# A change to a kernel

A Trainium2 kernel in raw Bass. Each change is traced through the code before it is run; then its result is given, and at the end why.

## The inputs

From the reference program:

~~~python
D_MODEL = 1024
BATCH = 1
SEQ = 128
DEPTH = 2
DEC_BATCH = 1
DEC_SEQ = 256
PAST_LEN = 128
GRID_W = 64
ROPE_BASE = 10000.0
EPS = 1e-6
Q_BLOCK = 128
MLA_HEADS = 8
MLA_NOPE = 64
MLA_ROPE = 32
MLA_V = 64
MLA_Q_RANK = 384
MLA_KV_RANK = 256
GQA_HEADS = 8
GQA_KV_HEADS = 2
GQA_DIM = 64
DIFF_HEADS = 4
DIFF_DIM = 64
DIFF_V = 2 * DIFF_DIM
N_EXPERTS = 16
EXPERT_FF = 1024
CAPACITY_FACTOR = 2
N_BRANCH = 3
IN_SIZES = (MLA_Q_RANK, MLA_KV_RANK, MLA_ROPE,
            GQA_HEADS * GQA_DIM, GQA_KV_HEADS * GQA_DIM, GQA_KV_HEADS * GQA_DIM,
            DIFF_HEADS * 2 * DIFF_DIM, DIFF_HEADS * 2 * DIFF_DIM, DIFF_HEADS * DIFF_V,
            D_MODEL, D_MODEL, D_MODEL)
IN_COLS = sum(IN_SIZES)
kernel_name = 'hybrid_diffusion_mla_gqa_diffattn_ec_step'
~~~

The reference program's inputs, by name, type and shape:

~~~text
x_prompt: float32 [1, 128, 1024]
x_sample: float32 [1, 256, 1024]
cache_mla_ckv: float32 [1, 2, 128, 256]
cache_mla_kpe: float32 [1, 2, 128, 32]
cache_gqa_k: float32 [1, 2, 128, 2, 64]
cache_gqa_v: float32 [1, 2, 128, 2, 64]
cache_diff_k: float32 [1, 2, 128, 4, 128]
cache_diff_v: float32 [1, 2, 128, 4, 128]
c: float32 [1, 1024]
c_ctx: float32 [1024]
w_ada: float32 [2, 1024, 6144]
b_ada: float32 [2, 6144]
norm1: float32 [2, 1024]
norm2: float32 [2, 1024]
w_in: float32 [2, 1024, 6048]
mla_q_norm: float32 [2, 384]
mla_kv_norm: float32 [2, 256]
mla_w_uq: float32 [2, 384, 768]
mla_w_uk: float32 [2, 256, 8, 64]
mla_w_uv: float32 [2, 256, 8, 64]
gqa_q_norm: float32 [2, 64]
gqa_k_norm: float32 [2, 64]
diff_lam_q1: float32 [2, 64]
diff_lam_k1: float32 [2, 64]
diff_lam_q2: float32 [2, 64]
diff_lam_k2: float32 [2, 64]
diff_subln: float32 [2, 128]
w_br_mla: float32 [2, 512, 1024]
w_br_gqa: float32 [2, 512, 1024]
w_br_diff: float32 [2, 512, 1024]
w_out: float32 [2, 1024, 1024]
w_router: float32 [2, 1024, 16]
w_gate: float32 [2, 16, 1024, 1024]
w_up: float32 [2, 16, 1024, 1024]
w_down: float32 [2, 16, 1024, 1024]
final_norm: float32 [1024]
~~~

## The kernel

This version passes the check below. Parts that the changes do not touch are left out, as marked.

~~~python
from contextlib import ExitStack
import math
import numpy as np
import concourse.bass as bass
from concourse import mybir
F32 = mybir.dt.float32
ALU = mybir.AluOpType
ACT = mybir.ActivationFunctionType
AX = mybir.AxisListType.X
P = 128
D = 1024
KC = D // P
DEPTH = 2
NT = 3
TOK = NT * P
# ... lines 16 to 19 left out
NE, FF = 16, 1024
CAP_S, CAP_P = 32, 16
CAP = CAP_S + CAP_P
XW = 64
ATT = 2976
SLOTS = 8
SLOT = 2048
# ... lines 27 to 30 left out
EXP_UNITS = 12
ALL_EXP = NE * EXP_UNITS
GE = 4
NG = NE // GE
BF = 512
ZA_W, ZG_W, ZD_W = 672, 768, 1536
# ... lines 37 to 41 left out
C_COS = C_ONE + P
# ... lines 43 to 50 left out
def constants(w):
# ... lines 52 to 56 left out
    at = C_COS
    tables = []
    for width in (64, 32):
        half = width // 4
        freqs = (np.float32(10000.0) ** (-np.arange(half, dtype=np.float32) / np.float32(half))).astype(np.float32)
# ... lines 62 to 72 left out
    for layer in range(DEPTH):
        c[:, C_LAM + 2 * layer] = lam_init(layer)
        c[:, C_LAM + 2 * layer + 1] = 1.0 - lam_init(layer)
        at = C_COLS + 64 * layer
        for name, n in (("norm1", KC), ("norm2", KC), ("b_ada", 6 * KC)):
            c[:, at:at + n] = np.asarray(w[name])[layer].reshape(n, P).transpose(1, 0)
# ... lines 79 to 81 left out
    c[:, C_COND:C_COND + KC] = np.asarray(w["c_ctx"]).reshape(KC, P).transpose(1, 0)
    c[:, C_COND + KC:C_W] = np.asarray(w["c"]).reshape(KC, P).transpose(1, 0)
# ... lines 84 to 87 left out
    def at(self, layer, n):
        return layer * self.per + (n + self.base)
# ... lines 90 to 95 left out
for _j, (_kind, _) in enumerate(JOBS):
    MAPS += [(_j, m) for m in range(1 if _kind == "mla" else 2)]
    OUTS += [(_j, m) for m in range(2 if _kind == "gqa" else 1)]
MAP_AT = {jm: n for n, jm in enumerate(MAPS)}
OUT_AT = {jm: n for n, jm in enumerate(OUTS)}
# ... lines 101 to 135 left out
USERS = [("c0", t, h) for t in range(NT) for h in range(2)]
# ... lines 137 to 148 left out
USER_AT = {u: n for n, u in enumerate(USERS)}
# ... lines 150 to 159 left out
def user_banks():
    fill_of = {u: (i, len(FILL[i]) - k) for i in range(NJ) for k, u in enumerate(FILL[i])}
    bank, before, latest, holder = [], [], {6: -2, 7: -1}, {}
    for n, user in enumerate(USERS):
# ... lines 164 to 168 left out
        bank.append(b)
        before.append(holder.get(b))
        latest[b], holder[b] = n, n
    return bank, before
# ... lines 173 to 183 left out
for _u in range(4):
    PLAN += [("ada", 0, 2 * _u), ("c0", _u), ("ada", 0, 2 * _u + 1)] if _u == 0 else \
        [("ada", 0, 2 * _u), ("ada", 0, 2 * _u + 1), ("c0", _u)]
# ... lines 187 to 194 left out
UNIT = {u: n for n, u in enumerate(PLAN)}
def placed(extra):
    place, order, uses, loads, last = {}, [], [0] * (SLOTS + extra), [0] * (SLOTS + extra), {}
    def put(layer, units, slots):
        loads[slots[0]] += 1
        for unit, slot in zip(units, slots):
            place[layer, unit] = slot, slots[0], loads[slots[0]], uses[slot] + 1
        order.append((layer, units, slots, [uses[slot] for slot in slots]))
        for slot in slots:
            uses[slot] += 1
            last[slot] = len(order)
    for layer in range(DEPTH):
# ... lines 207 to 209 left out
        whole = body.index(("ada", 1, KC - 1))
        turn = [n % SLOTS for n in range(whole)] + [4]
        turn += [(5, 0, 1, 2, 4, 3)[n % RING] for n in range(len(body) - len(turn))]
        for unit, n in zip(body, turn):
            put(layer, [unit], [ring[n]])
        at = [place[layer, u][0] for u in body[-RING:]]
# ... lines 216 to 222 stand in the diff
        else:
            turn = sooner + [11] + later + last_open
        for slot in (sooner + later if layer + 1 < DEPTH else turn) + turn:
            of, unit = ahead.pop(0) if ahead else (layer, experts.pop(0))
            put(of, [unit], [slot])
        once_more = turn if layer + 1 < DEPTH else []
# ... lines 229 to 231 left out
        for slot in once_more:
            put(layer, [experts.pop(0)], [slot])
        n = 0
        while experts:
            slots = turn[n % len(turn)]
            n += 1
            for part in [slots] if len(experts) > 12 else [[slot] for slot in slots[:len(experts)]]:
# ... lines 239 to 244 stand in the diff
        return 2 * ZA_W
    if kind in ("c1", "c2"):
        return 2 * 768
    if kind == "uq":
        return 768 * (2 if unit[1] == 0 else 1)
    return SLOT
def packed_attention(w):
    out = np.zeros((DEPTH, ATT_UNITS, P, SLOT), np.float32)
    w_ada = w["w_ada"].reshape(DEPTH, KC, P, 3, SLOT)
    w_in = w["w_in"].reshape(DEPTH, KC, P, -1).transpose(0, 2, 1, 3)
    w_uq = w["mla_w_uq"].reshape(DEPTH, QR // P, P, -1).transpose(0, 2, 1, 3)
    w_br = [w[f"w_br_{n}"].reshape(DEPTH, 4, P, D).transpose(0, 2, 1, 3) for n in ("mla", "gqa", "diff")]
    w_out = w["w_out"].reshape(DEPTH, KC, P, D).transpose(0, 2, 1, 3)
    for n, unit in enumerate(PLAN):
        kind, u = unit[0], unit[1]
        two = slice(2 * u, 2 * u + 2)
        if kind == "ada":
            part = w_ada[:, unit[2], :, u]
        elif kind in ("scale2", "gain2"):
            c = 1024 * (kind == "gain2")
            part = w_ada[:, two, :, 2, c:c + 1024].transpose(0, 2, 1, 3)
        elif kind == "c0":
            part = w_in[:, :, two, 0:ZA_W]
        elif kind == "c1":
            part = w_in[:, :, two, ZA_W:ZA_W + ZG_W]
        elif kind == "c2":
            c = ZA_W + ZG_W + 768 * (u // 4)
            part = w_in[:, :, 2 * (u % 4):2 * (u % 4) + 2, c:c + 768]
        elif kind == "uq":
            part = w_uq[:, :, two]
        elif kind.startswith("gate"):
            c = ATT + D * int(kind[4]) + 256 * u
            part = w_in[:, :, :, c:c + 256]
        elif kind.startswith("br"):
# ... lines 279 to 281 left out
        part = part.reshape(DEPTH, P, -1)
        out[:, n, :, 0:part.shape[2]] = part
    first = w["w_ada"][0].reshape(KC, P, 6, KC, P)[:, :, 0:2]
    for k in range(KC):
        out[0, UNIT["ada", 0, k]] = first[:, :, :, k].transpose(1, 0, 2, 3).reshape(P, SLOT)
    return out.reshape(DEPTH, ATT_UNITS * P, SLOT)
def packed_experts(w):
    parts = [w[n].reshape(DEPTH, NE, 4, 2, P, D).transpose(0, 1, 2, 4, 3, 5) for n in ("w_gate", "w_up", "w_down")]
    units = np.stack(parts, 2).reshape(DEPTH, ALL_EXP, P, SLOT)
    out = np.zeros((DEPTH, ALL_EXP, P * SLOT), np.float32)
    for layer, group, _, _ in placed(EXTRAS)[1]:
# ... lines 293 to 298 stand in the diff
def packed_vectors(w):
    out = np.zeros((DEPTH, P, VEC_W), np.float32)
    def put(at, x):
        out[:, :, at:at + x.shape[-1]] = x
        return at + x.shape[-1]
    at = 0
    for name in ("mla_q_norm", "mla_kv_norm", "gqa_q_norm", "gqa_k_norm", "diff_lam_q1", "diff_lam_q2", "diff_lam_k1",
                 "diff_lam_k2"):
        at = put(at, w[name][:, None, :])
    at = put(at, w["w_router"].reshape(DEPTH, KC, P, NE).transpose(0, 2, 1, 3).reshape(DEPTH, P, KC * NE))
    put(at, w["diff_subln"][:, :, None])
    at = VECS["cached"]
    for name in ("mla_ckv", "mla_kpe", "gqa_k", "gqa_v", "diff_k", "diff_v"):
        at = put(at, w["cache_" + name][0].reshape(DEPTH, P, -1))
    for name in ("mla_w_uk", "mla_w_uv"):
        at = put(at, w[name].reshape(DEPTH, 2, P, 512).transpose(0, 2, 1, 3).reshape(DEPTH, P, 1024))
    assert at == VECS["bias"]
    for j in range(4):
        for s in range(2):
            out[:, 32 * j + s, at:at + BF] = w["b_ada"][:, 2048 + BF * j:2048 + BF * j + BF]
            out[:, 32 * j + s, at + BF:at + BF + 256] = w["b_ada"][:, 5120 + 256 * j:5120 + 256 * j + 256]
# ... lines 320 to 324 left out
def backbone(nc, a):
    ctx = ExitStack()
    with ctx:
        arena = ctx.enter_context(nc.sbuf_tensor("arena", [P, 36800], F32))
        ring = ctx.enter_context(nc.sbuf_tensor("ring", [P, SLOTS, SLOT], F32))
        PS = ctx.enter_context(nc.psum_tensor("banks", [P, 8, BF], F32))
        def at(start, *shape):
            n = int(np.prod(shape))
            v = arena[:, start:start + n]
            names = "abcd"[:len(shape)]
            if len(shape) == 1:
                return v
            return v.rearrange(f"p ({' '.join(names)}) -> p {' '.join(names)}",
                               **{x: s for x, s in zip(names, shape)})
        hT = at(0, KC, TOK)
        XN = at(3072, NT, D)
        MG = at(3072, KC, TOK)
# ... lines 342 to 358 left out
        XN2 = at(9696, NT, D)
# ... lines 360 to 363 left out
        TMP = at(14816, 2, BF)
        SQG = at(3072, NT, 640)
        G1 = at(12768, 2, D)
# ... lines 367 to 373 left out
        YS = [at(5120, D), at(0, D)]
        AC = at(14816, BF)
        AT = at(15328, 4, P)
        DD = at(8192, NT, GE, CAP_S)
        DGT = [at(8576, TOK), at(8960, TOK)]
        AFT = at(8576, TOK)[0:NE]
        G2 = at(33760, BF)
        WK = at(8960, TOK)[0:NE]
        SN = at(14336, TOK)[0:NE]
        XG = at(12768, KC * GE * CAP + XW - CAP)
        AFF = at(9344, NT, NE)
# ... lines 385 to 390 stand in the diff
        X = at(28128, NT, D)
        GNQ = at(31200, QR)
        GNK = at(31584, KVR)
        GGQ = at(31840, 64)
        GGK = at(31904, 64)
        GNS, VEC, CTX, UKVS = at(31200, 768), at(34688 + C_W, 385), at(26080, 1568), at(15840, SLOT)
        ROW1 = at(31968, BF)
        ROW2 = at(32480, 256)
        ROW0 = at(33248, BF)
# ... lines 400 to 445 left out
        def columns(slot, q, h):
            c = TOK * q + HALF * h
            return slots[slot][:, 0:1536].rearrange("p (k n) -> p k n", k=2)[:, :, c:c + HALF]
# ... lines 449 to 452 left out
        def column_terms(units, f, q):
            b11, b12 = ([columns(units[u], q, h) for u in range(2)] for h in range(2))
            b21, b22 = ([columns(units[u], q, h) for u in range(2, 4)] for h in range(2))
# ... lines 456 to 458 left out
        def blocks(slot):
            w = slots[slot].rearrange("p (k n) -> p k n", k=KC)
            return w[:, 0:4, 0:P], w[:, 4:8, 0:P], w[:, 0:4, P:2 * P], w[:, 4:8, P:2 * P]
        def sem(name, per=0, base=0):
            return Signal(ctx.enter_context(nc.semaphore(name)), per, base)
        slots = [ring[:, i] for i in range(SLOTS)] + [at(c, SLOT) for c in EXTRA]
        assert len(EXTRA) == EXTRAS
        filled = [sem(f"filled{i}") for i in range(len(slots))]
        used = [sem(f"used{i}") for i in range(len(slots))]
        place, order = placed(EXTRAS)
        def span(group):
            if len(group) == 1:
                return slots[group[0]]
            if group[0] < SLOTS:
                return ring[:, group[0]:group[0] + 2].rearrange("p s n -> p (s n)")
            first, second = (EXTRA[i - SLOTS] for i in group)
            assert second == first + SLOT
            return at(first, 2 * SLOT)
        def held(g, e, c):
            first = c * GE * CAP + e * CAP
            return XG[:, first:first + XW]
# ... lines 480 to 505 left out
        sqd_ok, recd_ok, rootd_ok, ot2_ok = sem("sqd_ok", 4), sem("recd_ok", 1), sem("rootd_ok", 1), sem("ot2_ok", 1)
        sums_ok, gate_ok, tokens_ok = sem("sums_ok", 11), sem("gate_ok", 11), sem("tokens_ok", 3)
        tiles_ok, two_ok = sem("tiles_ok", 2), sem("two_ok", 6)
        rows_out, gain_out, g1_in, g2_in = sem("rows_out", 32), sem("gain_out", 64), sem("g1_in", 16), sem("g2_in", 64)
        x1_half, x1_ok, silu_ok = sem("x1_half", NT), sem("x1_ok", NT), sem("silu_ok", NE)
        shift_mm, shift_ok = sem("shift_mm", 2), sem("shift_ok", 2)
# ... lines 512 to 518 stand in the diff
        dgt_mm, dgt_ok = sem("dgt_mm", NG), sem("dgt_ok", NG)
        gu_mm = sem("gu_mm", 2 * NE)
        sig_ok, ac_ok, at_mm, at_ok = sem("sig_ok", NE), sem("ac_ok", NE, 1), sem("at_mm", NE, 1), sem("at_ok", NE)
        y_mm, y_ok = sem("y_mm", NE), sem("y_ok", NE, 1)
        comb_mm, comb_ok = sem("comb_mm", 6 * NG, 1), sem("comb_ok", 6 * NG, 1)
        dve_chain, pool_chain = sem("dve_chain", DVE_LINKS), sem("pool_chain", POOL_LINKS)
        yp_ok, gain_ok, prompt_ok = sem("yp_ok", 1), sem("gain_ok"), sem("prompt_ok")
# ... lines 526 to 529 left out
        def gather_prompt_bank(g, c):
            w = GE * CAP_P
# ... lines 532 to 542 left out
        def _(sp):
            sp.dma_start(CST[:, C_SEL:C_W], a["constants"][:, C_SEL:C_W]).then_inc(cond_in.s, 16)
            sp.dma_start(X[:, 0], a["x_prompt"].rearrange("b p d -> (b p) d")).then_inc(x_in[0].s, 16)
# ... lines 546 to 555 left out
            for of, units, group, taken in order:
                if units is None:
                    l, waiting = l + 1, dict(ready)
                    continue
                unit = units[0]
                if unit == ("c0", 0) and l == 0:
                    sp.dma_start(CST[:, 0:C_SEL], a["constants"][:, 0:C_SEL]).then_inc(const_in.s, 16)
                    for t in range(1, NT):
                        sp.dma_start(X[:, t], a["x_sample"].rearrange("b (t p) d -> t p (b d)", p=P)[t - 1])\
                            .then_inc(x_in[t].s, 16)
                for i, use in zip(group, taken):
                    if use:
                        sp.wait_ge(used[i].s, use)
                    if i in waiting and (unit[0] in ("expert", "gain2") or of > l):
                        apart(sp)
                        for signal, count in waiting.pop(i):
                            sp.wait_ge(signal.s, signal.at(l, count))
                i = group[0]
                if unit[0] == "expert":
# ... lines 575 to 580 stand in the diff
                    if unit in (("c0", 3), ("c1", 3)):
                        if l and unit[0] == "c0":
                            sp.wait_ge(comb_mm.s, comb_mm.at(l, 0))
                        for name, dst in (("norms", GNS), ("small", VEC), ("cached", CTX)) if unit[0] == "c0" else \
                                (("keyval", UKVS), ("bias", BR)):
                            c = VECS[name]
                            sp.dma_start(dst, a["w_vec"][l, :, c:c + dst.shape[1]]).then_inc(late_in.s, 16)
            sp.dma_start(FNG, a["final_norm"].rearrange("(o n) -> o n", o=1).to_broadcast([P, D]))\
              .then_inc(fn_in.s, 16)
            sp.wait_ge(prompt_ok.s, 1)
            sp.dma_start(a["y_prompt"].rearrange("b p d -> (b p) d"), XN[:, 0]).then_inc(y_out.s, 16)
            for t in range(1, NT):
                sp.wait_ge(xn_ok.s, xn_ok.at(DEPTH, t))
                sp.dma_start(a["y_sample"].rearrange("b (t p) d -> t p (b d)", p=P)[t - 1], XN[:, t])\
                  .then_inc(y_out.s, 16)
            sp.wait_ge(y_out.s, 16 * NT)
            sp.wait_ge(stored_a.s, 32 * DEPTH)
            sp.wait_ge(stored_g.s, 32 * DEPTH)
            sp.wait_ge(stored_d.s, 32 * DEPTH)
        @block.gpsimd
        def _(pool):
# ... lines 602 to 606 left out
            def rotate(l, z, heads, width, t):
                c0 = C_COS + 192 * t + (0 if width == 64 else 128)
                half = width // 4
                cos = CST[:, c0:c0 + width].rearrange("p (o n) -> p o n", o=1).to_broadcast([P, heads, width])
                sin = CST[:, c0 + width:c0 + 2 * width].rearrange("p (x h n) -> p x h n", x=2, h=2)
# ... lines 612 to 615 left out
                for h in range(2):
                    for x in range(2):
                        src = z[:, :, (2 * x + 1 - h) * half:(2 * x + 2 - h) * half]
                        sx = sin[:, x, h, :].rearrange("p (o n) -> p o n", o=1).to_broadcast([P, heads, half])
# ... lines 620 to 622 left out
            def tile_sums(l, sums):
                if sums is TS:
# ... lines 625 to 631 left out
            def column_sums(l, f, q):
                if f == GQA:
                    pool.wait_ge(user_mm.s, user_mm.at(l, USER_AT["c1", 0, 1] + 1))
                elif f:
                    pool.wait_ge(user_mm.s, user_mm.at(l, USER_AT["two", 0, q, M4] + 1))
                elif q:
                    pool.wait_ge(score_mm.s, score_mm.at(l, MAP_AT[7, 0] + 1))
                units = [place[l, second_unit(f, u)] for u in range(4)]
                for i, first, load, _ in units:
                    pool.wait_ge(filled[first].s, 16 * load)
                b11, b12, b21, b22, (t1, t2, t3, t4) = column_terms([i for i, _, _, _ in units], f, q)
# ... lines 643 to 658 left out
            def weight_sums(l, b, u):
                s1, s2, s4 = SUMS[sums_place(b, u)]
                i, first, load, _ = place[l, (f"gate{b}", u)]
                if (b, u) == (1, 0):
                    pool.wait_ge(user_mm.s, user_mm.at(l, USER_AT["two", 1, 1, M4] + 1))
                elif gate_count(b, u) == 1:
                    pool.wait_ge(mod_t.s, mod_t.at(l, 1))
                elif (b, u) == (0, 2):
                    pool.wait_ge(tr_mm.s, tr_mm.at(l, 3))
                    pool.wait_ge(stored_a.s, stored_a.at(l, 32))
                elif (b, u) == (1, 1):
# ... lines 670 to 675 left out
                pool.wait_ge(filled[first].s, 16 * load)
# ... lines 677 to 682 left out
            for l in range(DEPTH):
                links[0] = 0
                pool.wait_ge(user_act.s, user_act.at(l, evacuated(USER_AT["c0", 2, 1])))
# ... lines 686 to 756 left out
                for h in range(2):
                    pool.dma_start(a["gate_rows"][l, 0, :, BF * h:BF * h + BF], ROW1[32 * h:32 * h + 2])\
# ... lines 759 to 770 left out
                pool.dma_start(G1.rearrange("p s n -> p (s n)"), rows[l, 0].to_broadcast([P, 2 * D])).then_inc(g1_in.s, 16)
# ... lines 772 to 778 left out
                for h in range(2):
                    for s, lo, hi in ((1, 0, CAP_S), (0, CAP_S, CAP)):
                        row = rows[l, 1][:, D * s + BF * h:D * s + BF * h + BF]
                        pool.dma_start(G2[64 * h + lo:64 * h + hi], row.to_broadcast([hi - lo, BF])).then_inc(g2_in.s, 16)
# ... lines 783 to 788 left out
        def _(act):
# ... lines 790 to 809 left out
            def user(l, key, write):
                n = USER_AT[key]
                act.wait_ge(user_mm.s, user_mm.at(l, n + 1))
                write(PS[:, 2 * key[1] + key[2] if l == 0 and key[0] == "c0" else BANK[n]]).then_inc(user_act.s, 1)
# ... lines 814 to 817 left out
            def first_row(k):
# ... lines 819 to 821 left out
                half = slice(256 * (k % 2), 256 * (k % 2) + 256)
                nc.scalar.copy(ROW0[:, half], PS[:, 6, half]).then_inc(mod_row.s, 1)
# ... lines 824 to 831 left out
            def exps(l, j):
                kind, _ = JOBS[j]
                for m in range(1 if kind == "mla" else 2):
# ... lines 835 to 840 left out
                    for r, (lo, hi, bank, c) in enumerate(((0, 384, 0, 0), (384, 512, 0, 384), (512, 896, 1, 0))):
                        ins = nc.scalar.activation(PB[:, b, lo:hi], PS[:, 2 * m + bank, c:c + hi - lo], ACT.Exp,
# ... lines 843 to 899 left out
            for l in range(DEPTH):
# ... lines 901 to 918 left out
                for t in range(NT):
# ... lines 920 to 924 left out
                    act.wait_ge(user_act.s, user_act.at(l, evacuated(USER_AT["c0", t, 1])))
# ... lines 926 to 1036 left out
        def _(dve):
# ... lines 1038 to 1194 left out
            def product(l, key):
# ... lines 1196 to 1201 left out
                if key[0] == "two":
                    z, c = (ZG, TOK * u) if b == GQA else (ZD, 768 * b + TOK * u)
                    first, second = z[:, 1, c:c + TOK], z[:, 2, c:c + TOK]
                else:
                    first, second = ((MG[:, 2 * u], MG[:, 2 * u + 1]), (SG1[:, 0], SG1[:, 1]),
                                     (SG2[:, 2 * u], SG2[:, 2 * u + 1]))[b]
                if m == M2:
                    dve.wait_ge(user_act.s, user_act.at(l, evacuated(USER_AT[key[0], b, u, M1])))
                    ins = nc.vector.tensor_tensor(first[:, 0:HALF], ps, PM1, ALU.add)
                elif m == M6:
                    link(nc.vector.tensor_tensor(PU2, ps, PM1, ALU.add), l)
                    ins = nc.vector.tensor_tensor(PM1, PU2, PM5, ALU.add)
                elif m == M3:
                    dve.wait_ge(user_dve.s, user_dve.at(l, evacuated(USER_AT[key[0], b, u, M6])))
                    ins = nc.vector.tensor_tensor(first[:, HALF:TOK], ps, PM1, ALU.add)
                elif m == M7:
# ... lines 1218 to 1264 left out
            for l in range(DEPTH):
# ... lines 1266 to 1299 left out
                for i in range(NJ + 1):
# ... lines 1301 to 1316 left out
                    for key in FILL[i]:
# ... lines 1318 to 1321 left out
                        elif key[0] == "square":
                            mean_square(l, key[1])
                        elif key[0] in ("br0", "br1"):
                            branch(l, key)
                        elif key[0] in ("ada", "adat"):
# ... lines 1327 to 1356 left out
                def gain_rows():
                    dve.wait_ge(gain_mm.s, gain_mm.at(l, 1))
                    nc.vector.tensor_tensor(ROW0[:, 0:256], PS[:, 5 if ahead else 4, 0:256], BR[:, BF:BF + 256], ALU.add)\
# ... lines 1360 to 1365 left out
                def residual(i):
                    t = LATE[i]
                    for h in range(2):
                        n = USER_AT["out", t, h]
                        dve.wait_ge(user_mm.s, user_mm.at(l, n + 1))
                        x = X[:, t, BF * h:BF * h + BF]
                        nc.vector.scalar_tensor_tensor(out=TMP[:, h], in0=PS[:, BANK[n]], scalar=0.5,
                                                       in1=G1[:, min(t, 1), BF * h:BF * h + BF], op0=ALU.mult,
# ... lines 1374 to 1379 left out
                    if i == 2:
                        positions_out(0)
                        dispatch_part(0, 1, 2).then_inc(early_ok.s, 1)
# ... lines 1383 to 1385 left out
                    nc.vector.tensor_scalar(r, ST[:, t:t + 1], 1.0 / D, EPS, ALU.mult, ALU.add)\
# ... lines 1387 to 1392 left out
                def affinities(i):
                    t0, nt = STREAMS[i][0], len(STREAMS[i])
                    dve.wait_ge(router_mm.s, router_mm.at(l, i + 1))
# ... lines 1396 to 1428 left out
                def dispatch_part(g, t0, nt):
                    pos = POS[:, t0:t0 + nt, GE * g:GE * g + GE].rearrange("p t (e o) -> p t e o", o=1)\
                        .to_broadcast([P, nt, GE, CAP_S])
                    iota = IOTA.rearrange("p (o q s) -> p o q s", o=1, q=1).to_broadcast([P, nt, GE, CAP_S])
# ... lines 1433 to 1439 left out
                nc.vector.memset(XG[:, KC * GE * CAP:], 0.0).then_inc(pad_ok.s, 1)
# ... lines 1441 to 1445 left out
                def gather_out(g):
                    for c in range(1, KC, 2):
                        dve.wait_ge(gather_mm.s, gather_mm.in_group(l, g, gathered(g, c)))
                        held_c = XG[:, c * GE * CAP:(c + 1) * GE * CAP].rearrange("p (e s) -> p e s", e=GE)
                        if g:
                            nc.vector.tensor_scalar(held_c[:, :, 0:CAP_S],
                                                    gather_sample_bank(g, c).rearrange("p (e s) -> p e s", e=GE),
                                                    AA[:, 1, 1, c:c + 1], MODC[:, 1, 24 + c:25 + c], ALU.mult, ALU.add)
                        nc.vector.tensor_scalar(held_c[:, :, CAP_S:CAP],
                                                gather_prompt_bank(g, c).rearrange("p (e s) -> p e s", e=GE),
                                                AA[:, 1, 0, c:c + 1], MODC[:, 0, 24 + c:25 + c], ALU.mult, ALU.add)\
                            .then_inc(gather_dve.s, 1)
                def gates(g):
                    aff = AFF[:, :, GE * g:GE * g + GE].rearrange("p t (e o) -> p t e o", o=1)\
                        .to_broadcast([P, NT, GE, CAP_S])
                    if g == 0:
                        dve.wait_ge(early_ok.s, early_ok.at(l, 1))
                    dve.wait_ge(disp_ok.s, disp_ok.in_group(l, g, 1))
# ... lines 1464 to 1470 stand in the diff
                dve.wait_ge(g2_in.s, g2_in.at(l, 64))
                for g in range(NG):
                    for e in range(GE):
                        dve.wait_ge(sig_ok.s, sig_ok.in_group(l, g, e + 1))
                        nc.vector.tensor_tensor(AC, PS[:, e % 2], AC, ALU.mult).then_inc(silu_ok.s, 1)
# ... lines 1476 to 1481 stand in the diff
                        if e + 1 == GE and g + 1 < NG:
                            gather_out(g + 1)
                            gates(g + 1)
                        dve.wait_ge(y_mm.s, y_mm.in_group(l, g, e + 1))
                        if e == 0:
                            dve.wait_ge(comb_mm.s, comb_mm.in_group(l, g, 0))
                        for y, s, lo, hi in ((YS[1], 0, CAP_S, CAP), (YS[0], 1, 0, CAP_S)):
                            if (g, e, s) == (NG - 1, GE - 1, 1):
                                ins.then_inc(yp_ok.s, 1)
                            for h in range(2):
                                ins = nc.vector.tensor_tensor(y[32 * e:32 * e + hi - lo, BF * h:BF * h + BF],
                                                              PS[64 * h + lo:64 * h + hi, 5],
                                                              G2[64 * h + lo:64 * h + hi], ALU.mult)
                        ins.then_inc(y_ok.s, 1)
                    def add(n):
                        t, h = n // 2, n % 2
                        x = X[:, t, BF * h:BF * h + BF]
# ... lines 1499 to 1523 left out
        def _(pe):
            def arrived(l, *unit):
                i, first, load, _ = place[l, unit]
                pe.wait_ge(filled[first].s, 16 * load)
                return i
# ... lines 1529 to 1533 left out
            def user_bank(l, key):
                n = USER_AT[key]
                m = BEFORE[n]
                if m is not None and (l or USERS[m][0] != "c0"):
# ... lines 1538 to 1557 left out
            def router(l, n):
# ... lines 1559 to 1561 left out
                bank, col = 0, NE * max(t - 1, 0)
                for k in range(KC):
                    ins = pe.matmul(PS[:, bank, col:col + NE], H2[:, k], WA[:, min(t, 1), k],
# ... lines 1565 to 1567 left out
                if n:
                    ins.then_inc(router_mm.s, 1)
            def affinity_turn(l, i):
                pe.wait_ge(aff_ok.s, aff_ok.at(l, i + 1))
                for n, t in enumerate(STREAMS[i]):
# ... lines 1573 to 1575 left out
            def position_turn(l, i):
                pe.wait_ge(pos_ok.s, pos_ok.at(l, i + 1))
                apart(pe)
                for n, t in enumerate(STREAMS[i]):
                    ins = turn(PS[:, 0, 64 + NE * n:64 + NE * n + NE], SN[:, P * t:P * t + P], NE)
                ins.then_inc(pos_t.s, 1)
            def ada_block(l, i, k, ps):
                n = arrived(l, "ada", i, k)
                for j in range(4):
                    ins = pe.matmul(ps[32 * j:32 * j + 32], SC[:, k], slots[n][:, BF * j:BF * j + BF],
# ... lines 1586 to 1597 left out
            def first_rows(k):
                n = arrived(0, "ada", 0, k)
                if k >= 2:
                    pe.wait_ge(mod_row.s, k - 1)
                half = slice(256 * (k % 2), 256 * (k % 2) + 256)
                for i in range(2):
                    for j in range(4):
                        b = 2 * j + i
                        ins = pe.matmul(PS[32 * j:32 * j + 32, 6, half], SC[:, b], slots[n][:, 256 * b:256 * b + 256],
# ... lines 1607 to 1611 left out
            def first_cols(k):
                pe.wait_ge(mod_row.s, k + 1)
                for i in range(2):
                    c0 = 256 * (k % 2) + P * i
                    ins = pe.matmul(PS[:, 7, 4 * k + 2 * i:4 * k + 2 * i + 2], ROW0[:, c0:c0 + P], SEL, start=True, stop=True)
# ... lines 1617 to 1619 left out
            def first_project(k, t):
# ... lines 1621 to 1626 left out
                n = arrived(0, "c0", k // 2)
                for h in range(2):
                    c0 = (k % 2) * ZA_W + 336 * h
                    ins = pe.matmul(PS[:, 2 * t + h, 0:336], hT[:, k, P * t:P * t + P], slots[n][:, c0:c0 + 336],
# ... lines 1631 to 1637 left out
                elif k % 2 and t == NT - 1:
                    ins.then_inc(used[n].s, 1)
            def half_ada(l, kind, ps, k):
                n = arrived(l, kind, k // 2)
                for j in range(4):
                    c0 = 1024 * (k % 2) + 256 * j
                    ins = pe.matmul(ps[32 * j:32 * j + 32, 0:256], SC[:, k], slots[n][:, c0:c0 + 256],
# ... lines 1645 to 1649 left out
                elif k % 2:
# ... lines 1651 to 1656 left out
            def project(l, key, units, stride, width, col, t, last):
                ps = user_bank(l, key)
                for k in range(KC):
                    if key[0] == "c0" and key[2] == 0:
# ... lines 1661 to 1664 left out
                    if k % 2 == 0:
                        n = arrived(l, *units[k // 2])
                    c0 = (k % 2) * stride + col
                    ins = pe.matmul(ps[:, 0:width], hT[:, k, P * t:P * t + P], slots[n][:, c0:c0 + width],
# ... lines 1669 to 1676 left out
            def gate(l, b, c):
                ps = user_bank(l, (f"gate{b}", c))
                n = arrived(l, f"gate{b}", c // 2)
                w = slots[n].rearrange("p (k n) -> p k n", k=KC)
# ... lines 1681 to 1688 left out
            def product(l, key):
                b, u, m = key[1:]
                ps = user_bank(l, key)
                n = arrived(l, f"gate{b}", u)
# ... lines 1693 to 1698 left out
                lhs, rhs = {M5: (s1, T1), M1: (a11, b11), M2: (a12, b21), M6: (s2, T2), M3: (s4, b22), M7: (s3, T3),
                            M4: (a22, T4)}[m]
                for k in range(4):
                    ins = pe.matmul(ps[:, 0:HALF], lhs[:, k], rhs[:, k], start=k == 0, stop=k == 3)
# ... lines 1703 to 1707 left out
            def two(l, key):
                f, q, m = key[1:]
                ps = user_bank(l, key)
                units = [arrived(l, *second_unit(f, u)) for u in range(4)]
# ... lines 1712 to 1715 left out
                b11, _, b21, b22, sums = column_terms(units, f, q)
# ... lines 1717 to 1719 left out
                lhs, rhs = {M5: (s1, t1), M1: (a11, b11), M2: (a12, b21), M6: (s2, t2), M3: (s4, b22), M7: (s3, t3),
                            M4: (a22, t4)}[m]
                done = {M1: units[0:2], M3: units[2:4]}.get(m) if q else None
                for k in range(4):
                    ins = pe.matmul(ps[:, 0:HALF], lhs[:, k], rhs[k], start=k == 0, stop=k == 3)
                    if k == 0:
                        settle(ins)
                    if done and k == 1:
                        ins.then_inc(used[done[0]].s, 1)
                ins.then_inc(user_mm.s, 1)
                if done:
                    owed.append(done[1])
# ... lines 1732 to 1735 left out
            def branch(l, b, c):
                ps = user_bank(l, (f"br{b}", c))
                n = arrived(l, f"br{b}", c // 4)
# ... lines 1739 to 1743 left out
                w = slots[n].rearrange("p (k n) -> p k n", k=4)
# ... lines 1745 to 1753 left out
            def borrow(l, i, key):
                b = BANK[USER_AT[key]]
                if b < 6 and BEFORE[USER_AT[key]] is None:
                    if i + 1 == NJ:
                        done = (pt_act, pt_dve)[b - 4]
                        pe.wait_ge(done.s, done.at(l, OUT_AT[i - 1, 0] + 1))
                    elif b == 4:
# ... lines 1761 to 1763 left out
            def fill(l, key):
# ... lines 1765 to 1768 left out
                elif kind == "c2":
                    half, q = key[1] // 6, key[1] % 2
                    project(l, key, [("c2", 4 * half + u) for u in range(4)], 768, 384, 384 * q, 0, False)
                elif kind == "two":
# ... lines 1773 to 1793 left out
            def prep(l, j):
# ... lines 1795 to 1810 left out
                elif kind == "gqa":
                    if i == 0:
                        pe.wait_ge(gq_ok.s, gq_ok.at(l, 1))
                        for kt, src in enumerate((ZG[:, 0, G_K:G_K + 128], CTX_GK, ZG[:, 1, G_K:G_K + 128],
# ... lines 1815 to 1820 left out
                else:
# ... lines 1822 to 1824 left out
                    for kt, src in enumerate((ZD[:, 0, k0:k0 + P], CTX_DK[:, P * i:P * i + P], ZD[:, 1, k0:k0 + P],
# ... lines 1826 to 1830 left out
            def scores(l, j):
# ... lines 1832 to 1849 left out
                for bank, c0, t0, k0, k1 in ((0, 0, P, P, NKEY), (0, 384, 0, 0, P), (1, 0, 2 * P, P, NKEY)):
                    for m in range(2):
                        r = slice(64 * m, 64 * m + 64)
                        ins = settle(pe.matmul(PS[:, 2 * m + bank, c0:c0 + k1 - k0], q[r, t0:t0 + P], k[r, k0:k1],
                                               start=True, stop=True))
                        if bank == 1:
                            ins.then_inc(score_mm.s, 1)
            def turn_probs(l, j):
                for m in range(2 if JOBS[j][0] == "gqa" else 1):
                    n = OUT_AT[j, m]
                    pe.wait_ge(prob_ok.s, prob_ok.at(l, n + 1))
                    first, second = turn_banks(n)
                    for b in (first, second):
                        at_b = last_on(j, b)
                        if at_b is not None:
                            freed = user_dve if by_dve(USERS[at_b]) else user_act
                            pe.wait_ge(freed.s, freed.at(l, evacuated(at_b)))
                    if first == 4 and j + 1 < NJ:
                        pe.wait_ge(prep_act.s, prep_act.at(l, j + 2))
                        pe.wait_ge(prep_dve.s, prep_dve.at(l, key_preps(j + 1)))
                    elif first == 4:
# ... lines 1871 to 1873 left out
                    settle(turn(PS[:, first, 0:P], p[:, 384:512]))
                    for q, at_q in enumerate((0, 512)):
                        turn(PS[:, first, P * (q + 1):P * (q + 2)], p[:, at_q:at_q + P])
                    for kt in range(1, 3):
                        for q, at_q in enumerate((0, 512)):
# ... lines 1879 to 1881 left out
            def values(l, j):
# ... lines 1883 to 1890 left out
                for r, (job, m) in enumerate(values_of(j)):
# ... lines 1892 to 1894 left out
                    elif kind == "gqa":
# ... lines 1896 to 1910 left out
            for free in (router_mm, at_mm, comb_mm):
                pe.sem_inc(free.s, 1)
            pe.wait_ge(cond_ok.s, 1)
            for l in range(DEPTH):
# ... lines 1915 to 1934 left out
                else:
                    norm_turn(l, 0)
                    units = [("c0", u) for u in range(4)]
                    for t in range(NT):
                        for h in range(2):
                            project(l, ("c0", t, h), units, ZA_W, 336, 336 * h, t, (t, h) == (2, 1))
# ... lines 1941 to 1952 left out
                for c in range(2):
                    k0 = Z_KV + P * c
                    for kt, src in enumerate((ZA[:, 0, k0:k0 + P], CTX_CKV[:, P * c:P * c + P], ZA[:, 1, k0:k0 + P],
# ... lines 1956 to 1959 left out
                for kt, src in enumerate((ZA[:, 0, Z_PE:Z_PE + ROPE], CTX_KPE, KPR[:, 0], KPR[:, 1])):
# ... lines 1961 to 1963 left out
                for t in range(NT):
                    for h in range(2):
                        ps = user_bank(l, ("q", t, h))
                        for k in range(3):
                            n = arrived(l, "uq", k // 2)
                            c0 = (k % 2) * 768 + 384 * h
                            ins = pe.matmul(ps[:, 0:384], CQT[:, k, P * t:P * t + P],
                                            slots[n][:, c0:c0 + 384], start=k == 0, stop=k == 2)
# ... lines 1972 to 2016 left out
                def next_ada(first, last):
                    if l + 1 < DEPTH:
                        for k in range(first, last):
# ... lines 2020 to 2022 left out
                def gain(first, last):
                    for k in range(first, last):
# ... lines 2025 to 2032 left out
                def out(ps, t, h, k):
                    n = arrived(l, "wout", k // 2)
                    c0 = (k % 2) * D + BF * h
                    ins = pe.matmul(ps, MG[:, k, P * t:P * t + P], slots[n][:, c0:c0 + BF], start=k == 0,
# ... lines 2037 to 2064 left out
                def gather_sample(g, c):
                    if c < 2:
# ... lines 2067 to 2070 left out
                        else:
                            pe.wait_ge(early_ok.s, early_ok.at(l, 1))
                            pe.wait_ge(xn_t.s, xn_t.at(l, 2))
                    elif g:
# ... lines 2075 to 2084 left out
                def gates_turn(g):
                    pe.wait_ge(gated_ok.s, gated_ok.in_group(l, g, 1))
                    pe.wait_ge(gather_act.s, gather_act.in_group(l, g, 4))
                    if g:
                        pe.wait_ge(comb_ok.s, comb_ok.in_group(l, g, 0))
                    for t in range(NT):
# ... lines 2091 to 2105 stand in the diff
                        owed.append(i)
                position_turn(l, 0)
                if l + 1 < DEPTH:
                    next_ada(5, 6)
                else:
                    gain(0, 3)
# ... lines 2112 to 2132 left out
                for g in range(NG):
                    for e in range(GE):
# ... lines 2135 to 2147 left out
                        if e + 1 == GE and g + 1 < NG:
# ... lines 2149 to 2162 left out
                    if g + 1 < NG:
                        pe.wait_ge(gather_act.s, gather_act.in_group(l, g + 1, 4))
                        pe.wait_ge(gather_dve.s, gather_dve.in_group(l, g + 1, 4))
                        pe.wait_ge(y_ok.s, y_ok.in_group(l, g, GE))
                    else:
                        pe.wait_ge(yp_ok.s, yp_ok.at(l, 1))
                    for n in range(6):
                        t, h = n // 2, n % 2
                        if n == 2 and g + 1 == NG:
                            pe.wait_ge(y_ok.s, y_ok.in_group(l, g, GE))
                        pe.wait_ge(comb_ok.s, comb_ok.in_group(l, g, max(n - 1, 0) if g + 1 < NG else 0))
                        w = DGT[g % 2][:, P * t:P * t + P]
                        for c, c1 in ((0, 256), (256, BF)) if n == 0 else ((0, BF),):
                            ins = pe.matmul(combine_bank(g, n)[:, c:c1], w, YS[0 if t else 1][:, BF * h + c:BF * h + c1],
# ... lines 2177 to 2190 left out
def kernel(**inputs):
# ... lines 2192 to 2199 left out
    for name, pack, of in (("w_att", packed_attention, _ATT), ("w_exp", packed_experts, _EXP), ("w_vec", packed_vectors, _VEC)):
# ... lines 2201 to 2205 left out
    args["gate_rows"] = nc.dram_tensor("gate_rows", (DEPTH, 2, 2, D), F32, kind="Internal").ap()
# ... lines 2207 to 2211 left out
~~~

## The check

Each version is built for the chip and then run in the instruction-level simulator with its race detector on. The run must end, and the outputs must be finite and agree with the reference within bounds. A version can fail by a data race, a semaphore race, a deadlock, NaN or inf, wrong values, a read of memory that it has not written, or a refusal by the build. The simulator fills memory that was never written with NaN and refuses most reads of bytes that still belong to an earlier tile. The race detector takes semaphore waits and drains, with what follows from them, as order. Queue order serves between TensorE's matmuls and transposes, except in the row-tile case below; on another engine it does not order a compute instruction's write after an earlier compute instruction's read, whatever the distance. It also counts as data races, when nothing orders them, two engines on one PSUM bank and 32-partition quadrant, reads included; two matmuls from different row tiles of one tiling mode into one bank and quadrant; and two Pool instructions in which different Q7 cores both read or both write the same 16 partitions, the cores being counted from each operand's start partition. A wait on an engine's compute instruction covers its earlier compute instructions. Most reads of SBUF or PSUM bytes last written under another tensor's name are refused, padding included.

## Change 1, to the kernel above

~~~diff
--- before.py
+++ after.py
@@ -216,7 +216,7 @@
         ahead = [(layer, ("gain2", u)) for u in range(4)]
         if layer + 1 < DEPTH:
             ahead += [(layer + 1, ("ada", 0, k)) for k in range(KC)]
-        experts = [("expert", n) for n in range(ALL_EXP)]
+        experts = [("expert", n) for n in range(ALL_EXP) if n != ASIDE]
         sooner, later, last_open = [9, 10, 8, 16, 6, 7, 15, 17], at[0:2] + [12, 13], at[2:6] + [14]
         if layer + 1 < DEPTH:
             turn = sooner + [11] + later[0:1] + last_open + later[1:]
@@ -239,6 +239,7 @@
                 put(layer, [experts.pop(0) for _ in part], part)
         order.append((layer, None, None, None))
     return place, order
+ASIDE, ASIDE_BEHIND = 7, 18
 def unit_width(unit):
     kind = unit[0]
     if kind == "c0":
@@ -293,6 +294,7 @@
         if group and group[0][0] == "expert":
             n, m = group[0][1], len(group)
             out[layer, n:n + m] = units[layer, n:n + m].transpose(1, 0, 2).reshape(m, P * SLOT)
+    out[:, ASIDE] = units[:, ASIDE].reshape(DEPTH, P * SLOT)
     return out.reshape(DEPTH, ALL_EXP * P * SLOT)
 VECS = {"norms": 0, "small": 768, "cached": 1156, "keyval": 2724, "bias": 4772}
 VEC_W = 5540
@@ -385,6 +387,7 @@
         POS = at(9392, NT, NE)
         LG = at(9440, NT, NE)
         M8 = at(9488, 8)[0:NE]
+        HALVES = [YS[0], YS[1]]
         EXTRA = [17888, 19936, 21984, 31200, 6144, 15840, 3072, 1024, 24032, 26080]
         H2 = at(0, KC, P)
         FNG = at(11744, D)
@@ -512,7 +515,7 @@
         router_mm, logit_ok, aexp_ok, aff_ok = (sem("router_mm", 2, 1), sem("logit_ok", 2), sem("aexp_ok", 2),
                                                 sem("aff_ok", 2))
         aff_t, pos_ok, pos_t, disp_ok = sem("aff_t", 2), sem("pos_ok", 2), sem("pos_t", 2), sem("disp_ok", NG)
-        early_ok = sem("early_ok", 1)
+        early_ok, halves_in = sem("early_ok", 1), sem("halves_in", 32)
         gated_ok, pad_ok = sem("gated_ok", NG), sem("pad_ok", 1)
         sample_mm = sem("sample_mm", 2)
         gather_mm, gather_act, gather_dve = sem("gather_mm", KC * NG), sem("gather_act", 4 * NG), sem("gather_dve", 4 * NG)
@@ -575,6 +578,11 @@
                     c0, c1 = unit[1] * P * SLOT, (unit[1] + len(units)) * P * SLOT
                     sp.dma_start(span(group), a["w_exp"][l, c0:c1].rearrange("(p n) -> p n", p=P))\
                         .then_inc(filled[i].s, 16)
+                    if unit[1] == ASIDE_BEHIND:
+                        sp.wait_ge(router_mm.s, router_mm.at(l, 2))
+                        both = a["w_exp"][l, ASIDE * P * SLOT:(ASIDE + 1) * P * SLOT].rearrange("(p n) -> p n", p=P)
+                        for n, half in enumerate(HALVES):
+                            sp.dma_start(half, both[:, D * n:D * n + D]).then_inc(halves_in.s, 16)
                 else:
                     w = unit_width(unit)
                     sp.dma_start(slots[i][:, 0:w], w_att[of, UNIT[unit], :, 0:w]).then_inc(filled[i].s, 16)
@@ -1464,7 +1472,6 @@
                     dve.wait_ge(gather_mm.s, gather_mm.in_group(l, g, KC))
                     nc.vector.tensor_tensor(DD, DD, aff, ALU.mult).then_inc(gated_ok.s, 1)
                 gather_out(0)
-                nc.vector.memset(YS[1], 0.0)
                 gates(0)
                 if l + 1 < DEPTH:
                     first_cols(l + 1)
@@ -1476,6 +1483,8 @@
                         dve.wait_ge(silu_ok.s, silu_ok.in_group(l, g, e + 1))
                         dve.wait_ge(gu_mm.s, gu_mm.in_group(l, g, 2 * e + 2))
                         nc.vector.tensor_tensor(AC, AC, PS[:, 2 + e % 2], ALU.mult).then_inc(ac_ok.s, 1)
+                        if (g, e) == (0, 0):
+                            nc.vector.memset(YS[1], 0.0)
                         if e == 0 and g + 1 < NG:
                             dve.wait_ge(dgt_mm.s, dgt_mm.in_group(l, g, 1))
                             dispatch_part(g + 1, 0, NT).then_inc(disp_ok.s, 1)
@@ -2091,15 +2100,22 @@
                         ins = settle(turn(PS[:, 6, P * t:P * t + P], DD[:, t].rearrange("p e s -> p (e s)")))
                     ins.then_inc(dgt_mm.s, 1)
                 def wide(g, e, first, u, lhs, bank, done):
-                    i = arrived(l, "expert", (g * GE + e) * EXP_UNITS + first + u)
+                    n = (g * GE + e) * EXP_UNITS + first + u
+                    if n == ASIDE:
+                        pe.wait_ge(halves_in.s, halves_in.at(l, 32))
+                        i, parts = None, HALVES
+                    else:
+                        i = arrived(l, "expert", n)
+                        parts = [slots[i][:, 0:D], slots[i][:, D:2 * D]]
                     for k in range(2 * u, 2 * u + 2):
                         for h in range(2):
-                            c0 = (k % 2) * D + BF * h
-                            ins = pe.matmul(PS[64 * h:64 * h + 64, bank], lhs(k), slots[i][:, c0:c0 + BF],
+                            ins = pe.matmul(PS[64 * h:64 * h + 64, bank], lhs(k), parts[k % 2][:, BF * h:BF * h + BF],
                                             start=k == 0, stop=k == KC - 1)
                             if (k, h) == (0, 0):
                                 settle(ins)
-                    if u < 3:
+                    if i is None:
+                        ins.then_inc(done.s, 1)
+                    elif u < 3:
                         ins.then_inc(used[i].s, 1)
                     else:
                         ins.then_inc(done.s, 1)
~~~

### Trace

1. Hunks in order.
- `placed`: expert unit 7 leaves the list.
- `ASIDE, ASIDE_BEHIND = 7, 18` is added.
- `packed_experts` packs unit 7 on its own.
- `HALVES` names YS[0] (arena columns 0..1024) and YS[1] (5120..6144).
- New semaphore `halves_in`, 32 per layer.
- SP: after the load headed by unit 18 it waits for `router_mm` and issues two DMAs.
- DVE: the YS[1] memset moves from after `gather_out(0)` to after the first `ac_ok` product.
- PE `wide`: unit 7 reads HALVES, and has neither a `filled` wait nor a `used` increment.

2. Does the condition `unit[1] == ASIDE_BEHIND` ever fire? `unit` is `units[0]`, so 18 must head its load.
- Layer 0: `sooner + later` gives 12 slots, and `ahead` holds 4 + 8 = 12, so no expert goes there. The next `turn` has 8 + 1 + 1 + 5 + 3 = 18 slots. The experts are 0..6 and 8..18, which is 7 + 11 = 18. Unit 18 is the last of this turn, a single in slot 13.
- Layer 1: two turns of 18 are 36 slots, of which 4 go to gain2. That leaves 32 singles. Experts 0..3 take 6, 7, 15, 17; 4 takes 11; 5, 6, 8, 9 take `later`; 10..14 take `last_open`; 15..18 take 9, 10, 8, 16. Unit 18 is a single in slot 16.
It fires once per layer.

3. Can a pair join 6 and 8, where the packing uses `n:n+m`? Both are singles in each layer, so every pair starts beyond 18 and is contiguous. The tail count is now odd: 155 left in layer 0 if `once_more` is 18 long. With 12 or fewer left, `slots[:len(experts)]` handles a lone last unit if there is one. The rule for lines 229 to 231 is not printed.

4. Is the data right? `units[:, 7]` is (DEPTH, P, SLOT), reshaped to (DEPTH, P*SLOT), matching `out[:, ASIDE]`. The DMA view is `(p n)` with n = 2048. `both[:, 0:1024]` goes to HALVES[0] and the rest to HALVES[1]. The unit stores the even k first, then the odd k, and PE takes `parts[k % 2][:, BF*h:BF*h+BF]`, the same columns as the old `c0`. Unit 7 is expert 0's up weight with u = 3, so k = 6, 7; `stop` falls at k = 7 as before.

5. Semaphore counts. Each DMA adds 16, and PE waits for `halves_in.at(l, 32)`, which is 32 then 64. That is the full total of both, so no partial count can satisfy it. Layer 1's DMAs follow the router of layer 1, which PE reaches only after its layer 0 wait. With `i is None` the last matmul increments `done` only, and no slot is owed, which agrees with no slot having been filled.

6. Are bytes 0..1024 and 5120..6144 free when the DMAs start? `H2 = at(0, KC, P)` fills 0..1024 and the router reads it. `router_mm` starts from 1 by `pe.sem_inc`, and increments come only for n nonzero, two per layer by its declaration. `at(l, 2)` is 3 in layer 0, the last router matmul, so H2's reads are over. `MG` covers 3072..6144 and is read by `out`, whose PE matmuls come before the residual and norm that feed the last router. A wait on PE's instruction covers those. XN[:, 2] is also 5120..6144, while the second norm has XN2 at 9696. Slots 14 (3072..5120), 15 (1024..3072) and 12 (6144..8192) touch neither half. Other names over 5120..6144 may lie in lines 342 to 358, which are left out.

7. Can the SP wait close a cycle? The router needs attention and out weights, all earlier in the order than the experts. The subtler chain is that SP must load unit 18 before it issues the halves. In layer 0 slot 13 last held ("ada", 0, 7) of the next layer, and in layer 1 slot 16 held gain2 unit 3. If PE consumed those after expert 0's up product, PE would wait for ever. `next_ada(5, 6)` and `gain(0, 3)` stand right after `position_turn(l, 0)`. DVE runs `first_cols(l + 1)` and waits for `g2_in` before its expert loop. These place the rest of that work ahead of expert 0's activation product, and very probably ahead of PE's expert loop. The exact place is in lines 2112 to 2132, left out. The printed lines show no cycle.

8. The moved memset against PE's read. DVE waits `gu_mm.in_group(l, g, 2 * e + 2)`, which is 2 in group 0, the completion of the last up matmul and so of every read of HALVES. The memset follows that wait. It also follows the DMA write, since PE waited for it. YS[0] is first written after `y_mm`, later still.

9. Memset against later readers. The combine reads all 128 rows of YS[1]. The memset gives zeros to the rows that the 16-row prompt stores do not write. For group 0 PE waits `y_ok.in_group(l, g, GE)`, a DVE increment after the memset, so it is covered. Later groups overwrite the same rows.

10. Memset against the first y store, rows 0..16 of YS[1] on the same engine. Formerly the memset preceded `gated_ok`, which PE waited for, and `y_mm` returned the order. Now it follows `ac_ok`, so the `y_mm` wait does not cover it. Is that a race? It is a write after a write, with neither instruction reading those bytes. The stated checker rule denies queue order to a write after a read, which is not this pair. The Trainium skill's "VectorE: DVE Perf Modes" says the next op does not start until the pipe empties (one that is not held starts earlier), and reports stale reads after writes only, removed by one intervening DVE op. Here `dispatch_part(1, 0, NT)` lies between, as does a round trip through activation transpose and the down matmuls. The values therefore come out right. Whether the detector objects to such a pair is the residual doubt.

11. Neighbours: the first product's `ac_ok` increment still sits on its own instruction. `disp_ok` and `dgt_mm` are unchanged, and the removed memset carried no increment. Operands are legal: SBUF moving data [128, 512] and outputs in partitions 64h..64h+64 as before.

12. Weighing. The unit-18 trigger, packing and counts close on printed lines, and the reuse of both halves does for the names printed. The riskiest new access is the DMA into HALVES with the memset after it. The first is closed by `sp.wait_ge(router_mm.s, router_mm.at(l, 2))` and the second by the `gu_mm` wait. Remaining risks are the write-write pair on DVE, then a cycle through slot 13 or 16. The forecast is a pass.

Verdict before the run: it passes the check (chance of passing: 69 in 100).

### Result

The version failed with a data race.

~~~text
RaceCondition: Single-core race (core 0)
WRITE(arena) without proper synchronization with prior op WRITE(arena) which is DVE instruction #555, but this WRITE is only synchronized with DVE instructions through #554.
Prior Instruction I-4147 : DVE Memset out=[dt.float32@arena_set:[[36800, 128], [1, 1024]]] mode=Const constant=0 
Current Instruction I-4152 : DVE TensorTensor wait:S[comb_mm]>=1 out=[dt.float32@arena_set:[[36800, 16], [1, 512]]] in=[dt.float32@banks_set+133632:[[4096, 16], [1, 512]], dt.float32@arena_set+1211360:[[36800, 16], [1, 512]]] op=AluOpType.mult 
~~~

## Trying a fix

Step 10 names this pair: I-4147, the YS[1] memset at DVE #555, and I-4152, the first y store. The `y_mm` chain reaches only #554, the product with `ac_ok`. The fix puts the memset before that product, still behind the `gu_mm` wait that ends PE's reads.

~~~diff
--- before.py
+++ after.py
@@ -1483,7 +1483,7 @@
                         dve.wait_ge(silu_ok.s, silu_ok.in_group(l, g, e + 1))
                         dve.wait_ge(gu_mm.s, gu_mm.in_group(l, g, 2 * e + 2))
-                        nc.vector.tensor_tensor(AC, AC, PS[:, 2 + e % 2], ALU.mult).then_inc(ac_ok.s, 1)
                         if (g, e) == (0, 0):
                             nc.vector.memset(YS[1], 0.0)
+                        nc.vector.tensor_tensor(AC, AC, PS[:, 2 + e % 2], ALU.mult).then_inc(ac_ok.s, 1)
                         if e == 0 and g + 1 < NG:
                             dve.wait_ge(dgt_mm.s, dgt_mm.in_group(l, g, 1))
~~~

The `ac_ok` increment now follows the memset, so the chain through `at_mm`, `at_ok` and `y_mm` covers it before either half of YS[1] is stored. The `gu_mm` wait still protects PE's reads of unit 7. No count or operand changes and no new wait can close a cycle. What remains is a fault hidden behind the first, such as an unprinted use of the halves in layer 1 or the odd tail of expert loads. Chance of passing: 88 in 100.

The patched version passed the check.

The pass confirms that `ac_ok` after the memset orders both stores, and that the halves' loads and odd tail pass too; nothing was run on a chip. The patch cures the fault and keeps the whole change. The forecast's steps through `at_mm` and `at_ok` guess at left-out lines.

## Why change 1 failed

The rule comes from the check's text: on VectorE semaphore waits and drains, with what follows from them, count as order, for two writes as well. Before the change the memset stood ahead of `gates(0)`, whose product increments `gated_ok`. PE waits for that in `gates_turn`, so a later `y_mm` covered the memset.

On a chip harm is unlikely (not run): the Trainium skill's "VectorE: DVE Perf Modes" has the next op wait until the pipe empties unless it is not held, and here `dispatch_part(1, 0, NT)` and the down matmuls lie between the memset and the store.

The trace in hindsight. Step 10 failed. It found the exact pair and the missing cover, then let it go because the rule on a write after a read "is not this pair". That sentence only sharpens the rule before it: semaphore waits and drains make order, and queue order serves "between TensorE's matmuls and transposes", except in the row-tile case. The chip timing in step 10 speaks only to the values. The step left the detector as "the residual doubt", though the check's text settles it, and step 12 forecast a pass over it.

Step 1 also swapped the halves. `YS = [at(5120, D), at(0, D)]` puts YS[0] at 5120..6144 and YS[1] at 0..1024. The union used in step 6 is unchanged, and no other verdict turns on it. The cycle weighed in step 7 did not occur, since the patched version keeps that load order and passes.

To carry over. When a VectorE write without an increment is moved later, find the next increment on a compute instruction of that engine and check that a wait before the next read or write of those bytes reaches it; where that next access is VectorE's own, a drain between the two also counts as order. For this detector neither intervening instructions nor VectorE's queue order replace these.
